# A change to a kernel

A Trainium2 kernel in raw Bass. Each change is traced through the code before it is run; then its result is given, and at the end why.

## The inputs

From the reference program:

~~~python
D_MODEL = 1024
BATCH = 1
SEQ = 256
DEPTH = 1
HEAD_DIM = 64
D_MIX = D_MODEL
N_HEADS_A = (D_MIX // 2) // HEAD_DIM
N_KV_A = 2
N_HEADS_B = (D_MIX // 2) // HEAD_DIM
DILATED_CONFIGS = ((128, 1), (512, 4), (2048, 16))
Q_BLOCK = 128
GRID_W = 64
ROPE_THETA = 10000.0
D_FF = 2816
EPS = 1e-6
NEG_INF = -1e30
A_Q = N_HEADS_A * HEAD_DIM
A_KV = N_KV_A * HEAD_DIM
B_QKV = N_HEADS_B * HEAD_DIM
QKV_COLS = A_Q + 2 * A_KV + 3 * B_QKV
QKV_SPLITS = (A_Q, A_Q + A_KV, A_Q + 2 * A_KV, A_Q + 2 * A_KV + B_QKV, A_Q + 2 * A_KV + 2 * B_QKV)
DEPTH_2 = 2
RG_WIDTH = 512
RG_HEADS = 8
RG_HEAD_DIM = RG_WIDTH // RG_HEADS
RG_CONV = 4
RG_C = 8.0
SB_HEADS = 8
SB_HEAD_DIM = 64
SB_WIDTH = SB_HEADS * SB_HEAD_DIM
SB_QBLOCK = 128
AB_IN = 2 * RG_WIDTH + 3 * SB_WIDTH
AB_MIX = RG_WIDTH + SB_WIDTH
S5_WIDTH = 512
S5_GROUP = 16
S5_GROUPS = S5_WIDTH // S5_GROUP
S5_STATE = 64
MOBA_HEADS = 4
MOBA_HEAD_DIM = 128
MOBA_WIDTH = MOBA_HEADS * MOBA_HEAD_DIM
MOBA_BLOCK = 256
MOBA_TOPK = 3
def setup_inputs(seed=0):
    out = dict(first_inputs(seed))
    for name, value in second_inputs(seed + 1).items():
        if name != "x":
            out[name + "_2"] = value
    return out
def setup_inputs(seed=0):
    import zlib
    import numpy as np
    out = dict(_drawn_inputs(seed))
    spreads = {}
    factors = {'ffn1_post_g': 3.761,
     'mix_post_g': 3.157,
     'q_norm_g': 5.809,
     'k_norm_g': 5.641,
     'ffn2_pre_g': 5.547,
     'ffn2_post_g': 7.597,
     'ab_norm_2': 8.0,
     'ab_conv_b_2': 4.82,
     'ab_gate_a_b_2': 29.134,
     'ab_gate_x_b_2': 24.065,
     'cd_norm_2': 124.736,
     'cd_lam_re_2': 64.0,
     'cd_lam_im_2': 37.76,
     'cd_log_dt_2': 45.064,
     'cd_b_re_2': 53.344,
     'cd_b_im_2': 51.032,
     'cd_c_re_2': 54.144,
     'cd_c_im_2': 52.552,
     'cd_glu_b_2': 200.0,
     'ffn_norm_2': 21.382,
     'final_norm_2': 192.588}
    for name, (base, spread) in spreads.items():
        noise = np.random.default_rng([zlib.crc32(name.encode()), seed]).standard_normal(out[name].shape)
        drawn = base * np.exp(spread * noise) if base else spread * noise
        out[name] = __import__('jax').numpy.asarray(drawn.astype(out[name].dtype))
    for name, factor in factors.items():
        out[name] = (out[name] * factor).astype(out[name].dtype)
    return out
~~~

## The kernel

This version passes the check below. Parts that the changes do not touch are left out, as marked.

~~~python
from contextlib import ExitStack
import math
import numpy as np
import concourse.bass as bass
from concourse import mybir
F32 = mybir.dt.float32
F32R = mybir.dt.float32r
ACT = mybir.ActivationFunctionType
ALU = mybir.AluOpType
AX = mybir.AxisListType
P = 128
SEQ = 256
TT = SEQ // P
D = 1024
KC = D // P
FF = 2816
FCH = FF // P
HD = 64
EPS = 1e-6
NEG = -1e30
GU = 2 * KC * P
# ... lines 22 to 32 left out
COL_GAIN = 0
# ... lines 34 to 39 left out
COL_GLUB = COL_DSKIP + 4
# ... lines 41 to 44 left out
COL_HALFPI = COL_SEL + 2
COL_EPS = COL_HALFPI + 1
N_COLS = COL_EPS + 2
# ... lines 48 to 54 stand in the diff
BOTH = (((2, 20),),) * 4
def both_at(f, i):
    return any(first <= i < end for first, end in BOTH[f])
def both_count(f, i):
    return sum(min(max((i if g == f else FCH) - first, 0), end - first) for g in range(f + 1) for first, end in BOTH[g])
ROPES = (2, 0, 1, 3, 5, 4, 6)
ROPE_AT = (0, 1, 2, 3, 4, 6, 7)
# ... lines 62 to 74 left out
FFN_ITEM = [part_base("ffn", n) for n in range(4)]
MIX_ITEM = [part_base("mix", n) for n in range(3)]
# ... lines 77 to 83 stand in the diff
class Step:
    def __init__(self, sem):
# ... lines 86 to 89 left out
    def done(self, engine):
        engine.wait_ge(self.sem, self.count)
def build(nc, a):
    with ExitStack() as ctx:
# ... lines 94 to 98 left out
        hT_both = sb("hT", [P, KC, 2, SEQ], F32R)
        hT = [hT_both[:, :, part, :] for part in range(2)]
        gu_raw = sb("gu_raw", [P, 2, GU])
        dn_raw = sb("dn_raw", [P, 2, D])
        gu = [sb("gu_" + part, [P, 2, GU], F32R) for part in ("high", "low")]
# ... lines 104 to 108 left out
        ident = sb("ident", [P, P])
# ... lines 110 to 119 left out
        ps = ctx.enter_context(nc.psum_tensor("ps", [P, 8 * 512], F32))
        def bank(i, n=1):
            return ps[:, i * 512:(i + n) * 512]
# ... lines 123 to 140 left out
        squares = scratch[:, 5632:5632 + 2048].rearrange("p (k n) -> p k n", k=4)
# ... lines 142 to 151 left out
        vA = take(TT * P).rearrange("p (t n) -> p t n", t=TT)
        vB = take(TT * 512).rearrange("p (t n) -> p t n", t=TT)
        raw = take(2 * 512).rearrange("p (r n) -> p r n", r=2)
# ... lines 155 to 171 left out
        after = at[0]
# ... lines 173 to 192 left out
        after = at[0]
# ... lines 194 to 197 left out
        st = {n: small[:, 160 + 2 * k:162 + 2 * k + 2 * (n in ("ss", "pss"))] for k, n in
# ... lines 199 to 204 left out
        s5p = {n: small[:, 182 + 16 * k:198 + 16 * k] for k, n in
               enumerate(["sin", "cos", "re1", "im1", "re2", "im2", "re3", "im3", "re4", "im4"])}
        def col(k, n=1):
            return cols[:, k:k + n]
# ... lines 209 to 214 stand in the diff
            "sq_done", "std_ready", "last_half", "half_high", "rinv_ready", "rB_psum", "rB_ready", "hT_psum", "hT_high", "hT_low",
            "gate_scaled", "gate_sum", "up_sum", "gate_rest", "up_rest", "gelu_done", "vfree",
# ... lines 217 to 223 stand in the diff
            "tables_ready", "exp_dt", "lam_e", "lam_den", "lam_rden", "lam_s", "s5_arg", "s5_trig", "s5_rden", "angles", "trig",
            "zeroed", "conv_done", "gates_done", "rg_act", "rg_q", "rg_sqrt", "rg_ix", "rg_y", "rg_high", "rg_done",
# ... lines 226 to 230 left out
        gu_loaded = [s["gu_loaded0"], s["gu_loaded1"]]
        dn_loaded = [s["dn_loaded0"], s["dn_loaded1"]]
        def loaded(item):
            return 16 * (item // 2 + 1)
# ... lines 235 to 238 left out
        PASSES = ((0, 0), (0, 1), (1, 0))
        def wait_used(engine, g):
            for f in range(4):
                if FFN_ITEM[f] <= g < FFN_ITEM[f] + FCH:
                    engine.wait_ge(s["up_ready"], FCH * f + g - FFN_ITEM[f] + 1)
            for m in range(3):
                if MIX_ITEM[m] <= g < MIX_ITEM[m] + MIX_IN[m] + MIX_OUT:
                    engine.wait_ge(s["proj_done"], UNITS[m] + g - MIX_ITEM[m] + 1)
        def wait_bank(engine, p, k):
            n = p // 2
            if p % 2 == 0:
                engine.wait_ge(*((s["ffn_bank"], 3 * n + k + 1) if k < 3 else (s["down_done"], FCH * (n + 1))))
            elif k < 2:
                engine.wait_ge(s["mix_t0"], 2 * n + k + 1)
# ... lines 253 to 264 stand in the diff
            elif m == 1:
                if j < 8:
                    engine.wait_ge(s["vfree"], j + 1)
                else:
                    engine.wait_ge(s["proj_free"], j - 5)
            elif j in (4, 7):
                engine.wait_ge(s["proj_free"], 5 if j == 4 else 6)
            else:
                engine.wait_ge(s["vfree"], 8 + (j + 1 if j < 4 else j))
        def rope_heads(r):
            return 2 if r == 2 else 4
# ... lines 276 to 287 left out
        def by_gate(buffer):
            return buffer[:, 0, :].rearrange("p (w n) -> p w n", w=2)
# ... lines 290 to 297 stand in the diff
            sp_.dma_start(ident[:, :], a["ident"]).then_inc(s["ident_loaded"], 16)
            first_item = a["wgu"][0].rearrange("p (w n) -> p w n", w=2)
            for h, arrived in enumerate(("first_loaded", "gu_loaded0")):
                hs = slice(h * 512, h * 512 + 512)
                sp_.dma_start(x[:, :, hs], a["x"][:, :, hs]).then_inc(s["x_loaded%d" % h], 16)
                sp_.dma_start(by_gate(gu_raw)[:, :, hs], first_item[:, :, hs]).then_inc(s[arrived], 16)
# ... lines 304 to 309 stand in the diff
                        u, c = first_out + (g - first_out) // 2 * 2, out_half(m, g - first_out) * 1024
                        sp_.dma_start(gu_raw[:, slot, :].rearrange("p (u n) -> p u n", u=2),
                                      a["wgu"][u:u + 2, :, c:c + 1024].rearrange("u p n -> p u n")) \
                           .then_inc(gu_loaded[slot], 16)
                        return
                sp_.dma_start(gu_raw[:, slot, :], a["wgu"][stored_at(g) if isinstance(g, int) else g]).then_inc(gu_loaded[slot], 16)
            def load_dn(d, slot, guard=True):
                if guard:
                    sp_.wait_ge(s["dn_split"], d - 1)
                sp_.dma_start(dn_raw[:, slot, :], a["wdn"][d]).then_inc(dn_loaded[slot], 16)
# ... lines 320 to 341 left out
            for name, value, t, half in (("final_act", 1, 0, 0), ("final_dve", 1, 1, 0), ("final_dve", 2, 1, 1)):
                hs = slice(half * 512, half * 512 + 512)
                sp_.wait_ge(s[name], value)
                sp_.dma_start(a["out"][:, t, hs], postw[:, t, hs]).then_inc(s["out_stored"], 16)
            sp_.wait_ge(s["out_stored"], 16 * 2 * TT)
        @block.tensor
        def _(pe):
            def transposes(n, t, h):
                for c in range(4 * h, 4 * h + 4):
                    if c % 4 == 0 and n == 0:
                        pe.wait_ge(s["x_loaded%d" % h], 16)
                    elif c % 4 == 0:
# ... lines 354 to 360 stand in the diff
                    nc.tensor.matmul(bank(b)[:, SEQ:SEQ + P], ident[:, :], ident[:, :], start=True, stop=True)
            def broadcast_rinv(k, b):
                pe.wait_ge(s["rinv_ready"], TT * (0, 2, 3, 4, 5, 6)[k] + TT)
                for t in range(TT):
                    i = nc.tensor.matmul(bank(b)[:, t * P:(t + 1) * P],
                                         st["rinv"][:, t:t + 1].broadcast_to([P, P]), ident[:, :],
# ... lines 367 to 373 stand in the diff
                else:
                    pe.wait_ge(s["gu_split"], item + 1)
                if not isinstance(G, int) or G >= 2:
                    pe.wait_ge(s["prod_done"], G - 1)
                for w in range(2):
                    if first == 0 and w == 1:
                        pe.wait_ge(s["gu_split"], item + 1)
# ... lines 381 to 469 left out
                down_end(G0 + FCH - 2)
            def project(m, v, feature, halves=range(2)):
# ... lines 472 to 478 stand in the diff
                        for pw_, px in PASSES:
                            wk = gu[pw_][:, sl, k * SEQ:(k + 1) * SEQ]
                            cut_ = slice(h * P, (h + 1) * P)
                            lhsT, rhs = ((wk[:, cut_], hT[px][:, k, :]) if feature
                                         else (hT[px][:, k, cut_], wk))
                            i = nc.tensor.matmul(unit_bank(v)[:, h * SEQ:(h + 1) * SEQ], lhsT, rhs,
                                                 start=(pw_, px, k) == (0, 0, 0),
                                                 stop=(pw_, px, k) == (1, 0, KC - 1))
                if h == 1:
                    i.then_inc(s["proj_done"], 1)
            def project_first(m, n, feature, after_three):
                item = MIX_ITEM[m]
                sl = item % 2
                pe.wait_ge(s["gu_split"], item + 1)
                for k in range(KC):
                    wait_hT(n, k)
                    if k == 3:
                        after_three()
                    for h in range(2):
                        for pw_, px in PASSES:
                            wk = gu[pw_][:, sl, k * SEQ:(k + 1) * SEQ]
                            cut_ = slice(h * P, (h + 1) * P)
                            lhsT, rhs = ((wk[:, cut_], hT[px][:, k, :]) if feature
                                         else (hT[px][:, k, cut_], wk))
                            i = nc.tensor.matmul(unit_bank(0)[:, h * SEQ:(h + 1) * SEQ], lhsT, rhs,
# ... lines 504 to 509 stand in the diff
            def rope_transposes(k):
                pe.wait_ge(s["rop_ready"], k + 1)
                if k:
                    pe.wait_ge(s["ropT_evac"], k)
                w = rope_heads(ROPES[k]) * HD
                for c in range(w // P):
                    for t in range(TT):
                        i = nc.tensor.transpose(bank(2)[:, c * SEQ + t * P:c * SEQ + (t + 1) * P],
                                                rop[:, k % 2, t * w + c * P:t * w + (c + 1) * P], ident[:, :])
                i.then_inc(s["ropT_psum"], 1)
# ... lines 520 to 604 left out
            pe.wait_ge(s["ident_loaded"], 16)
            for t in range(TT):
# ... lines 607 to 623 stand in the diff
            rope_transposes(3)
            pair_transposes(0)
            project(0, 6, False, (0,))
# ... lines 627 to 858 left out
        def _(act):
# ... lines 860 to 878 left out
            def gu_high(g):
                if g >= 2:
                    wait_used(act, g - 2)
                act.wait_ge(gu_loaded[g % 2], loaded(g))
                nc.scalar.activation(gu[0][:, g % 2, :], gu_raw[:, g % 2, :], ACT.Copy) \
                  .then_inc(s["gu_high"], 1)
            def gu_high_half(g, w):
                wait_used(act, g - 2)
                act.wait_ge(gu_loaded[g % 2], loaded(g))
# ... lines 888 to 893 stand in the diff
            def warm_sqrt():
                step.mark(nc.scalar.activation(st["warm"][:, 0:1], col(COL_HALFPI), ACT.Sqrt))
                step.done(act)
            def norm(n, tiles=range(TT)):
                for t in tiles:
                    if n == 0:
                        act.wait_ge(s["x_loaded%d" % t], 16)
                    else:
                        for half in range(2):
                            wait_x(act, n - 1, 2 * t + half)
                    nc.scalar.activation(postw[:, t, :], x[:, t, :], ACT.Square,
                                         accum_out=st["ss"][:, t:t + 1]).then_inc(s["sq_done"], 1)
                    act.wait_ge(s["sq_done"], TT * n + t + 1)
                    nc.scalar.activation(st["std"][:, t:t + 1], st["ss"][:, t:t + 1], ACT.Sqrt,
                                         scale=1.0 / D, bias=col(COL_EPS)).then_inc(s["std_ready"], 1)
            def norm_last():
# ... lines 910 to 914 left out
                nc.scalar.activation(st["std"][:, 0:1], st["ss"][:, 0:1], ACT.Sqrt,
                                     scale=1.0 / D, bias=col(COL_EPS)).then_inc(s["std_ready"], 1)
                wait_x(act, 6, 2)
                nc.scalar.activation(squares[:, 2, :], x[:, 1, 0:512], ACT.Square,
                                     accum_out=st["ss"][:, 2:3]).then_inc(s["sq_done"], 1)
                act.wait_ge(s["sq_done"], TT * N_NORM + 2)
                act.wait_ge(s["final_mean"], 1)
                nc.scalar.activation(st["std"][:, 1:2], st["ss"][:, 2:3], ACT.Sqrt,
                                     scale=1.0 / D, bias=st["mean0"][:, 0:1]).then_inc(s["std_ready"], 1)
                act.wait_ge(s["rinv_ready"], TT * N_NORM + 1)
                for k in range(2):
                    act.wait_ge(s["final_gain"], k + 1)
                    hs = slice(k * 512, k * 512 + 512)
                    nc.scalar.activation(postw[:, 0, hs], postw[:, 0, hs], ACT.Copy,
# ... lines 929 to 934 stand in the diff
                    nc.scalar.activation(hT[0][:, c, :], chunk(n, c), ACT.Copy, scale=col(COL_GAIN + n * KC + c)) \
                      .then_inc(s["hT_high"], 1)
            def ffn(f, side={}):
                base, G0 = FFN_ITEM[f], FCH * f
                def step_of(i, r=None, at=0):
                    both = both_at(f, at)
# ... lines 941 to 999 left out
            def evacuate(m, v, dst):
                act.wait_ge(s["proj_done"], UNITS[m] + v + 1)
                for t in range(TT):
                    i = nc.scalar.activation(dst[:, t, :], bank(v % 2)[:, t * SEQ:(t + 1) * SEQ], ACT.Copy,
                                             scale=st["rinv"][:, t:t + 1])
# ... lines 1005 to 1010 stand in the diff
                    act.wait_ge(s["gained"], 4 * p + t + 1)
# ... lines 1012 to 1018 stand in the diff
                t, first = k // 2, k % 2 == 0
# ... lines 1020 to 1026 stand in the diff
                    step.done(act)
                else:
                    nc.scalar.activation(st["pstd"][:, t:t + 1], st["pss"][:, k:k + 1], ACT.Sqrt, scale=1.0 / D,
                                         bias=st["pmean0"][:, t:t + 1]).then_inc(s["pstd_ready"], 1)
            def head_exps(m):
                act.wait_ge(s["max_ready"], PAIRS + m + 1)
                for t in range(TT):
                    to = probs[m][:, t * SEQ:(t + 1) * SEQ]
                    i = nc.scalar.activation(to, to, ACT.Exp, bias=stat[:, m, t:t + 1], scale=1.0,
                                             accum_out=stat[:, m, 2 + t:3 + t])
# ... lines 1037 to 1048 left out
            for k in range(4):
                if k == 2:
                    act.wait_ge(gu_loaded[0], loaded(0))
                ks = slice(k * 256, k * 256 + 256)
                nc.scalar.activation(by_gate(gu[0])[:, :, ks], by_gate(gu_raw)[:, :, ks], ACT.Copy) \
                  .then_inc(s["first_high" if k < 3 else "gu_high"], 1)
                norm_out(0, range(2 * k, 2 * k + 2))
            act.wait_ge(gu_loaded[1], loaded(1))
            for w, done in enumerate(("first_high", "gu_high")):
                nc.scalar.activation(gu[0][:, 1, w * 1024:w * 1024 + 1024], gu_raw[:, 1, w * 1024:w * 1024 + 1024],
                                     ACT.Copy).then_inc(s[done], 1)
            dn_high_first(0)
            norm(0)
            step.mark(nc.scalar.activation(st["warm"][:, 0:1], col(COL_HALFPI), ACT.Silu))
# ... lines 1063 to 1073 stand in the diff
                nc.scalar.activation(rope_dst(ROPES[k]), bank(2)[:, 0:n * SEQ]
                                     .rearrange("p (c q) -> p c q", q=SEQ), ACT.Copy) \
                  .then_inc(s["ropT_evac"], 1)
            def rope_raw(k):
                v, r = ROPE_AT[k], ROPES[k]
                if k >= 2:
                    act.wait_ge(s["rop_ready"], k - 1)
# ... lines 1081 to 1095 stand in the diff
                nc.scalar.activation(qk["std"][:, 0:nh], qk["var"][:, 0:nh], ACT.Sqrt).then_inc(s["qkstd_ready"], 1)
            def values_in(v):
                act.wait_ge(s["proj_done"], v + 1)
                c = 0 if v == 5 else SEQ
                for t in range(TT):
                    i = nc.scalar.activation(vB[:, t, c:c + SEQ], bank(v % 2)[:, t * SEQ:(t + 1) * SEQ], ACT.Copy,
                                             scale=st["rinv"][:, t:t + 1])
                i.then_inc(s["proj_free"], 1)
            def pair_exps(p):
# ... lines 1105 to 1107 left out
                for e in range(2):
                    for t in range(TT):
                        to = pair_probs[:, p % 2, 2 * SEQ * e + t * SEQ:2 * SEQ * e + (t + 1) * SEQ]
                        dense = p < PAIRS // 2
                        i = nc.scalar.activation(
                            to, bank(4 + e)[:, t * SEQ:(t + 1) * SEQ] if dense else to, ACT.Exp,
                            bias=pair_stat(p, 0)[:, e, t:t + 1], scale=HD ** -0.5 if dense else 1.0,
                            accum_out=pair_stat(p, 2)[:, e, t:t + 1])
                i.then_inc(s["p_ready"], 1)
            def pair_pT_out(p):
# ... lines 1118 to 1120 left out
                nc.scalar.activation(pair_pT[:, p % 2, :], bank(6, 2), ACT.Copy).then_inc(s["pt_ready"], 1)
            def pair_high(p):
                act.wait_ge(s["v_done"], p + 1)
# ... lines 1124 to 1138 stand in the diff
            next_high(4)
            rope_in_out(2)
# ... lines 1141 to 1223 left out
            def next_high(v):
                gu_high(MIX_ITEM[1] + v + 2)
# ... lines 1226 to 1373 left out
        def _(dve):
# ... lines 1375 to 1379 left out
            def gu_low_half(g, w):
# ... lines 1381 to 1383 left out
                if w == 1:
                    i.then_inc(s["gu_split"], 1)
# ... lines 1386 to 1388 left out
            def next_splits(f):
                dve.wait_ge(s["dn_high"], FCH * f + 1)
                nc.vector.tensor_tensor(dn[1][:, 0, :], dn_raw[:, 0, :], dn[0][:, 0, :], ALU.subtract) \
                  .then_inc(s["dn_split"], 1)
            def low_of(c, src, name, value, done, dst=hT):
# ... lines 1394 to 1407 stand in the diff
                    nc.vector.scalar_tensor_tensor(
                        hT[1][:, c, :], chunk(n, c),
                        col(COL_GAIN + n * KC + c), hT[0][:, c, :], ALU.mult, ALU.subtract) \
                      .then_inc(s["hT_low"], 1)
            def norm_final():
# ... lines 1413 to 1415 left out
                nc.vector.tensor_tensor_reduce(out=squares[:, 3, :], in0=x[:, 1, 512:], in1=x[:, 1, 512:], scale=1.0,
                                               scalar=0.0, op0=ALU.mult, op1=ALU.add,
                                               accum_out=st["ss"][:, 3:4]).then_inc(s["final_square"], 1)
# ... lines 1419 to 1428 left out
                    nc.vector.scalar_tensor_tensor(postw[:, 1, hs], x[:, 1, hs], st["rinv"][:, 1:2],
                                                   gpost[:, 1, hs], ALU.mult, ALU.mult).then_inc(s["final_dve"], 1)
# ... lines 1431 to 1512 left out
            def gained(p, k):
                t, hs = half_of(k)
                if p % 2:
                    i = nc.vector.tensor_tensor(postw[:, t, hs], bank(k), gpost[:, p % 2, hs], ALU.mult)
                else:
                    i = nc.vector.scalar_tensor_tensor(postw[:, t, hs], bank(k), st["rinv"][:, t:t + 1],
                                                       gpost[:, p % 2, hs], ALU.mult, ALU.mult)
                i.then_inc(s["gained"], 1)
            def row_factor(p, t):
                dve.wait_ge(s["pstd_ready"], TT * p + t + 1)
                step.mark(nc.vector.reciprocal(st["prinv"][:, t:t + 1], st["pstd"][:, t:t + 1]))
# ... lines 1524 to 1530 stand in the diff
                t, hs = half_of(k)
                wait_bank(dve, p, k)
                if p % 2:
                    i = nc.vector.tensor_tensor(x[:, t, hs], x[:, t, hs], bank(k), ALU.add)
                else:
# ... lines 1536 to 1543 stand in the diff
                row_factor(p, 0)
                normed_x(p, 0)
                gained(p, 1)
                row_factor(p, 1)
                normed_x(p, 2)
                normed_x(p, 1)
                norm_low(p + 1, range(2))
                gained(p, 3)
                norm_low(p + 1, range(2, 3))
                normed_x(p, 3)
                norm_low(p + 1, range(3, KC))
                norm_rows(p + 1)
# ... lines 1556 to 1576 left out
            for k in range(4):
                dve.wait_ge(*((s["first_high"], k + 1) if k < 3 else (s["gu_high"], 1)))
                ks = slice(k * 256, k * 256 + 256)
                nc.vector.tensor_tensor(by_gate(gu[1])[:, :, ks], by_gate(gu_raw)[:, :, ks], by_gate(gu[0])[:, :, ks],
                                        ALU.subtract).then_inc(s["first_low" if k < 3 else "gu_split"], 1)
# ... lines 1582 to 1584 left out
            dve.wait_ge(s["gu_high"], 2)
            gu_low_half(1, 1)
# ... lines 1587 to 1593 stand in the diff
                    nh = tab.shape[3]
                    for t in range(TT):
                        i = nc.vector.tensor_tensor(
                            tab[:, part, t, :, :],
# ... lines 1598 to 1603 stand in the diff
            dve.wait_ge(s["s5_arg"], 1)
            nc.vector.reciprocal(s5c[:, 2, :], chw[:, 4, :]).then_inc(s["s5_rden"], 1)
            def flat(tab):
                return tab.rearrange("p t h d -> p (t h d)")
            def rope_squares(k):
                w = TT * rope_heads(ROPES[k]) * HD
                src, sq = raw[:, k % 2, 0:w], kTB.rearrange("p c q -> p (c q)")[:, 0:w]
                dve.wait_ge(s["raw_ready"], k + 1)
                step.mark(nc.vector.tensor_tensor(sq, src, src, ALU.mult))
                step.done(dve)
                step.mark(nc.vector.tensor_reduce(qk["ss"][:, 0:w // HD], sq.rearrange("p (h d) -> p h d", d=HD),
                                                  AX.X, ALU.add))
                step.done(dve)
                nc.vector.tensor_scalar(qk["var"][:, 0:w // HD], qk["ss"][:, 0:w // HD], 1.0 / HD, EPS,
                                        ALU.mult, ALU.add).then_inc(s["qkvar_ready"], 1)
# ... lines 1619 to 1649 left out
            def next_low(v):
                gu_low(MIX_ITEM[0] + v + 2)
            def pair_max(p):
# ... lines 1653 to 1661 left out
                for e in range(2):
                    for t in range(TT):
                        f = 2 * SEQ * e + t * SEQ
                        step.mark(nc.vector.tensor_tensor_reduce(
                            out=pair_probs[:, p % 2, f:f + SEQ], in0=bank(4 + e)[:, t * SEQ:(t + 1) * SEQ],
                            in1=biasB[:, t, :], scale=HD ** -0.5, scalar=-3e38, op0=ALU.add, op1=ALU.max,
                            accum_out=top[:, e, t:t + 1]))
# ... lines 1669 to 1677 left out
            def pair_low(p):
                dve.wait_ge(s["o_high"], p + 1)
# ... lines 1680 to 1694 stand in the diff
            next_low(3)
            rope_sum(3)
# ... lines 1697 to 1729 left out
            pair_low(6)
            out_low(0, 0)
# ... lines 1732 to 1751 stand in the diff
            normed_x(1, 3)
            norm_low(2, range(4))
            dve.wait_ge(s["gu_high"], FFN_ITEM[1] + 2)
# ... lines 1755 to 1766 left out
            def next_low(v):
                gu_low(MIX_ITEM[1] + v + 2)
# ... lines 1769 to 2154 left out
    wgu = np.concatenate([
        ffn_gu(w["ffn1_w_gate"][0], w["ffn1_w_up"][0]),
        mix_gu([qa, qkv[:, 512:], wo]),
        ffn_gu(w["ffn2_w_gate"][0], w["ffn2_w_up"][0]),
        mix_gu([ab, w["ab_w_out_2"][0]]),
        ffn_gu(w["ffn_w_gate_2"][0], w["ffn_w_up_2"][0]),
# ... lines 2161 to 2245 left out
~~~

## The check

Each version is built for the chip and then run in the instruction-level simulator with its race detector on. The run must end, and the outputs must be finite and agree with the reference within bounds. A version can fail by a data race, a semaphore race, a deadlock, NaN or inf, wrong values, a read of memory that it has not written, or a refusal by the build. The simulator fills memory that was never written with NaN and refuses most reads of bytes that still belong to an earlier tile.

## Change 1, to the kernel above

~~~diff
--- before.py
+++ after.py
@@ -48,7 +48,7 @@
 MIX_IN = (9, 10, 8)
 MIX_OUT = 4
 PAIRS = 8
-ORDER0 = (2, 0, 1, 3, 5, 7, 4, 6, 8)
+ORDER0 = (None, None, None, None, 5, 7, 4, 6, 8)
 ORDER1 = (0, 1, 4, 6, 5, 7, 2, 3, 8, 9)
 ORDER2 = (0, 1, 2, 4, 6, 3, 5, 7)
 HEADS = 4
@@ -77,7 +77,7 @@
 N_ITEMS = FFN_ITEM[3] + FCH
 def stored_at(item):
     for m, order in enumerate((ORDER0, ORDER1, ORDER2)):
-        if 0 <= item - MIX_ITEM[m] < len(order):
+        if 0 <= item - MIX_ITEM[m] < len(order) and order[item - MIX_ITEM[m]] is not None:
             return MIX_ITEM[m] + order[item - MIX_ITEM[m]]
     return item
 UNITS = [sum(MIX_IN[:m]) + MIX_OUT * m for m in range(4)]
@@ -209,6 +209,7 @@
         def in_time(v):
             return v.rearrange("p (b s) -> p s b", b=S5_T)
         s = {n: sem(n) for n in [
+            "tile_psum", "tile_high", "tile_low", "pair_t0", "pair_half",
             "x_loaded0", "x_loaded1", "early_loaded", "s5c_loaded", "late_loaded", "ab_loaded", "cd_loaded",
             "biasM_loaded", "gu_loaded0", "gu_loaded1", "dn_loaded0", "dn_loaded1", "gpost_loaded", "gpost_ffn2", "gpost_final", "out_stored",
             "ident_loaded", "first_loaded", "first_high", "first_low", "filler_set",
@@ -217,7 +218,7 @@
             "gu_high", "gu_split", "dn_high", "dn_split",
             "gate_ready", "up_ready", "silu_ready", "prod_done", "act_high", "act_ready", "down_done",
             "ffn_bank", "mix_t0",
-            "psq_done", "pstd_ready", "gained", "x_ready", "final_square", "final_mean", "final_gain", "final_dve", "final_act",
+            "psq_done", "pstd_ready", "gained", "x_ready", "final_square", "final_mean", "post_mean", "final_gain", "final_dve", "final_act",
             "proj_done", "proj_free", "raw_ready", "qkvar_ready", "qkstd_ready", "xn_ready", "t2_ready",
             "rop_ready", "ropT_psum", "ropT_evac",
             "s_ready", "max_ready", "p_ready", "pn_ready", "pt_psum", "pt_ready", "v_done", "o_high", "o_ready",
@@ -253,12 +254,18 @@
             else:
                 engine.wait_ge(s["proj_done"], UNITS[n] + MIX_IN[n] + 2 if k == 2 else UNITS[n + 1])
         def wait_x(engine, p, k):
-            order = (0, 1, 2, 3) if p in (1, 6) else (0, 2, 1, 3)
+            order = (0, 1, 2, 3) if p in (0, 1, 6) else (0, 2, 1, 3)
             engine.wait_ge(s["x_ready"], 4 * p + order.index(k) + 1)
         def unit_bank(pos):
             return ps[:, 256:768] if pos == 0 else bank(3) if pos == 1 else bank(pos % 2)
+        def pair_of(pair, t):
+            return bank(6 * pair + t)
+        def by_pair(buffer, slot):
+            return buffer[:, slot, :].rearrange("p (u n) -> p u n", u=2)
         def wait_unit(engine, m, j):
-            if m == 0 and j in ROPE_AT:
+            if m == 0 and j == "pair 0":
+                engine.wait_ge(s["raw_ready"], 2)
+            elif m == 0 and j in ROPE_AT:
                 engine.wait_ge(s["raw_ready"], ROPE_AT.index(j) + 1)
             elif m == 0:
                 engine.wait_ge(s["proj_free"], 1 if j == 5 else 2)
@@ -290,8 +297,10 @@
         def chunk(n, c):
             return ps[:, 512 * (4 + c % 4) + c // 4 * SEQ:][:, 0:SEQ] if n in (1, 3) else \
                 ps[:, 2048 + c * SEQ:2048 + (c + 1) * SEQ]
+        def hT_base(n):
+            return KC * (n - (n > 1))
         def chunk_done(n, c):
-            return KC * n + (c if n in (1, 3) else c // 2 * 2 + 1) + 1
+            return hT_base(n) + (c if n in (1, 3) else c // 2 * 2 + 1) + 1
         block = ctx.enter_context(nc.Block())
         @block.sync
         def _(sp_):
@@ -304,6 +313,12 @@
             def load_gu(g, slot, guard=True):
                 if guard:
                     sp_.wait_ge(s["gu_split"], g - 1)
+                if isinstance(g, int) and 0 <= g - MIX_ITEM[0] < 4:
+                    u, c = MIX_ITEM[0] + (g - MIX_ITEM[0]) // 2, (g - MIX_ITEM[0]) % 2 * 1024
+                    sp_.dma_start(by_pair(gu_raw, slot),
+                                  a["wgu"][u:u + 3:2, :, c:c + 1024].rearrange("u p n -> p u n")) \
+                       .then_inc(gu_loaded[slot], 16)
+                    return
                 for m in range(3):
                     first_out = MIX_ITEM[m] + MIX_IN[m]
                     if isinstance(g, int) and first_out <= g < first_out + MIX_OUT:
@@ -354,7 +369,9 @@
                         wait_x(pe, n - 1, 2 * t + h)
                     i = nc.tensor.transpose(chunk(n, c)[:, t * P:(t + 1) * P], x[:, t, c * P:(c + 1) * P],
                                             ident[:, :])
-                    if t == 1:
+                    if n == 1:
+                        i.then_inc(s["tile_psum"], 1)
+                    elif t == 1:
                         i.then_inc(s["hT_psum"], 1)
             def fill(n, b):
                 for _ in range(n):
@@ -367,7 +384,7 @@
                                          start=True, stop=True)
                 i.then_inc(s["rB_psum"], 1)
             def wait_hT(n, k):
-                pe.wait_ge(s["hT_low"], KC * n + k + 1)
+                pe.wait_ge(s["hT_low"], hT_base(n) + k + 1)
             def gate_up(h, sl, item, G, both=False, first=None, between=None):
                 if first == 0:
                     pe.wait_ge(s["first_low"], 4)
@@ -472,7 +489,9 @@
                 item = MIX_ITEM[m] + v
                 sl = item % 2
                 pe.wait_ge(s["gu_split"], item + 1)
-                if v >= 2:
+                if (m, v) in ((0, 4), (0, 5)):
+                    wait_unit(pe, 0, "pair 0")
+                elif v >= 2:
                     wait_unit(pe, m, 0 if v < 4 else v - 2)
                 for h in halves:
                     for k in range(KC):
@@ -504,6 +523,24 @@
                                                  start=(pw_, px, k) == (0, 0, 0),
                                                  stop=(pw_, px, k) == (1, 0, KC - 1))
                 i.then_inc(s["proj_done"], 1)
+            def pair_unit(pair, q, t, ks, ready=None):
+                item = MIX_ITEM[0] + 2 * pair + q
+                for k in ks:
+                    if pair == 1 and t == 0 and q == 0 and k % 4 in (0, 2):
+                        pe.wait_ge(*((s["pair_half"], 1) if k == 0 else (s["gu_split"], item + 1)))
+                    elif k % 4 == 0:
+                        pe.wait_ge(s["gu_split"], item + 1)
+                    if ready is not None:
+                        pe.wait_ge(*ready(k))
+                    for pw_, px in PASSES:
+                        both = gu[pw_][:, item % 2, :].rearrange("p (u k n) -> p k u n", u=2, k=4)[:, k % 4]
+                        i = nc.tensor.matmul(pair_of(pair, t).rearrange("p (u n) -> p u n", u=2),
+                                             hT[px][:, k, t * P:(t + 1) * P], both,
+                                             start=(pw_, px, k) == (0, 0, 0), stop=(pw_, px, k) == (1, 0, KC - 1))
+                if t == 1:
+                    i.then_inc(s["proj_done"], 1)
+                elif ks[-1] == KC - 1:
+                    i.then_inc(s["pair_t0"], 1)
             def rest_of_x(n):
                 transposes(n, 0, 1)
                 transposes(n, 1, 1)
@@ -607,17 +644,27 @@
                 transposes(0, t, 0)
             fill(7, 1)
             ffn(0, 0, lambda: rest_of_x(0))
-            fill(5, 7)
+            def chunk_of(t):
+                return lambda k: (s["tile_low"], KC * t + k + 1)
             transposes(1, 0, 0)
-            fill(3, 7)
+            transposes(1, 0, 1)
+            fill(3, 0)
+            pair_unit(0, 0, 0, range(4), chunk_of(0))
+            pair_unit(0, 1, 0, range(4, 5), chunk_of(0))
             transposes(1, 1, 0)
-            project_first(0, 1, False, lambda: rest_of_x(1))
-            for v in range(1, 3):
-                project(0, v, False)
-            for k in range(3):
-                rope_transposes(k)
-                if k < 2:
-                    project(0, 3 + k, False)
+            pair_unit(0, 1, 0, range(5, 7), chunk_of(0))
+            transposes(1, 1, 1)
+            pair_unit(0, 1, 0, range(7, 8), chunk_of(0))
+            for q in range(2):
+                pair_unit(0, q, 1, range(4 * q, 4 * q + 4), chunk_of(1))
+            pair_unit(1, 0, 0, range(4))
+            pair_unit(1, 0, 1, range(4))
+            pair_unit(1, 1, 0, range(4, 8))
+            rope_transposes(0)
+            pair_unit(1, 1, 1, range(4, 8))
+            rope_transposes(1)
+            project(0, 4, False)
+            rope_transposes(2)
             pair_scores(0)
             project(0, 5, False)
             pair_scores(1)
@@ -888,6 +935,13 @@
                 ws = slice(w * 1024, w * 1024 + 1024)
                 nc.scalar.activation(gu[0][:, g % 2, ws], gu_raw[:, g % 2, ws], ACT.Copy) \
                   .then_inc(s["half_high" if w == 0 else "gu_high"], 1)
+            def pair_high_half(w):
+                g = MIX_ITEM[0] + 2
+                wait_used(act, g - 2)
+                act.wait_ge(gu_loaded[g % 2], loaded(g))
+                ks = slice(w * 512, w * 512 + 512)
+                nc.scalar.activation(by_pair(gu[0], g % 2)[:, :, ks], by_pair(gu_raw, g % 2)[:, :, ks], ACT.Copy) \
+                  .then_inc(s["half_high" if w == 0 else "gu_high"], 1)
             def dn_high_first(f):
                 act.wait_ge(dn_loaded[0], loaded(FCH * f))
                 nc.scalar.activation(dn[0][:, 0, :], dn_raw[:, 0, :], ACT.Copy).then_inc(s["dn_high"], 1)
@@ -929,6 +983,12 @@
                                          scale=st["rinv"][:, 0:1]).then_inc(s["final_act"], 1)
                 act.wait_ge(s["final_act"], 2)
                 act.dma_start(a["out"][:, 0, 512:], postw[:, 0, 512:]).then_inc(s["out_stored"], 16)
+            def tile_out(n, t):
+                ts_ = slice(t * P, (t + 1) * P)
+                for c in range(KC):
+                    act.wait_ge(s["tile_psum"], KC * t + c + 1)
+                    nc.scalar.activation(hT[0][:, c, ts_], chunk(n, c)[:, ts_], ACT.Copy,
+                                         scale=col(COL_GAIN + n * KC + c)).then_inc(s["tile_high"], 1)
             def norm_out(n, chunks=range(KC)):
                 for c in chunks:
                     act.wait_ge(s["hT_psum"], chunk_done(n, c))
@@ -1005,6 +1065,18 @@
                 i.then_inc(s["proj_free"], 1)
             def out_high(m, u):
                 gu_high(MIX_ITEM[m] + MIX_IN[m] + u + 2)
+            def post_ffn_square(k):
+                t = k // 2
+                wait_bank(act, 0, k)
+                if k == 1:
+                    act.wait_ge(s["gained"], 1)
+                nc.scalar.activation(squares[:, k, :], bank(k), ACT.Square, scale=st["rinv"][:, t:t + 1],
+                                     accum_out=st["pss"][:, k:k + 1]).then_inc(s["psq_done"], 1)
+                if k % 2:
+                    act.wait_ge(s["psq_done"], k + 1)
+                    act.wait_ge(s["post_mean"], t + 1)
+                    nc.scalar.activation(st["pstd"][:, t:t + 1], st["pss"][:, k:k + 1], ACT.Sqrt, scale=4.0 / D,
+                                         bias=st["pmean0"][:, t:t + 1]).then_inc(s["pstd_ready"], 1)
             def post_ffn(p):
                 for t in range(TT):
                     wait_bank(act, p, 2 * t + 1)
@@ -1012,7 +1084,7 @@
                     nc.scalar.activation(squares[:, 2 * t:2 * t + 2, :].rearrange("p k n -> p (k n)"), bank(2 * t, 2),
                                          ACT.Square, scale=st["rinv"][:, t:t + 1],
                                          accum_out=st["pss"][:, t:t + 1]).then_inc(s["psq_done"], 1)
-                    act.wait_ge(s["psq_done"], 3 * p + t + 1)
+                    act.wait_ge(s["psq_done"], 3 * p + t + 3)
                     nc.scalar.activation(st["pstd"][:, t:t + 1], st["pss"][:, t:t + 1], ACT.Sqrt,
                                          scale=4.0 / D, bias=col(COL_EPS + 1)).then_inc(s["pstd_ready"], 1)
             def post_mix_square(k):
@@ -1020,7 +1092,7 @@
                 wait_bank(act, 1, k)
                 nc.scalar.activation(squares[:, k, :], bank(k), ACT.Square,
                                      accum_out=st["pss"][:, k:k + 1]).then_inc(s["psq_done"], 1)
-                act.wait_ge(s["psq_done"], 2 + (0, 2, 1, 3)[k] + 1)
+                act.wait_ge(s["psq_done"], 4 + (0, 2, 1, 3)[k] + 1)
                 if first:
                     step.mark(nc.scalar.activation(st["pmean0"][:, t:t + 1], st["pss"][:, k:k + 1], ACT.Identity,
                                                    scale=1.0 / D, bias=col(COL_EPS)))
@@ -1063,11 +1135,11 @@
             step.done(act)
             ffn(0, {2: post_gains, 4: space_constants, 6: mix_constants, 8: first_exps})
             warm_sqrt()
-            post_ffn(0)
-            norm_out(1, range(4))
-            norm(1, (0,))
-            norm_out(1, range(4, KC))
-            norm(1, (1,))
+            for k in range(2 * TT):
+                post_ffn_square(k)
+            for t in range(TT):
+                tile_out(1, t)
+                norm(1, (t,))
             def rope_in_out(k):
                 act.wait_ge(s["ropT_psum"], k + 1)
                 n = rope_heads(ROPES[k]) // 2
@@ -1081,15 +1153,25 @@
                 act.wait_ge(s["proj_done"], v + 1)
                 w = rope_heads(r) * HD
                 src = unit_bank(v).rearrange("p (t n) -> p t n", t=TT)
-                if k == 0:
-                    act.wait_ge(s["rinv_ready"], 4)
                 for t in range(TT):
-                    if r == 2:
-                        nc.scalar.activation(vA[:, t, :], src[:, t, P:2 * P], ACT.Copy,
-                                             scale=st["rinv"][:, t:t + 1])
                     i = nc.scalar.activation(raw[:, k % 2, t * w:(t + 1) * w], src[:, t, 0:w], ACT.Copy,
                                              scale=st["rinv"][:, t:t + 1])
                 i.then_inc(s["raw_ready"], 1)
+            def pair_raw(k, t):
+                pair, r = k // 2, ROPES[k]
+                act.wait_ge(*((s["pair_t0"], pair + 1) if t == 0 else (s["proj_done"], 2 * pair + 2)))
+                if k >= 2:
+                    act.wait_ge(s["rop_ready"], k - 1)
+                if k == 0:
+                    act.wait_ge(s["rinv_ready"], 3 + t)
+                w = rope_heads(r) * HD
+                src = pair_of(pair, t)[:, SEQ * (r in (2, 3)):]
+                if r == 2:
+                    nc.scalar.activation(vA[:, t, :], src[:, P:2 * P], ACT.Copy, scale=st["rinv"][:, t:t + 1])
+                i = nc.scalar.activation(raw[:, k % 2, t * w:(t + 1) * w], src[:, 0:w], ACT.Copy,
+                                         scale=st["rinv"][:, t:t + 1])
+                if t == 1:
+                    i.then_inc(s["raw_ready"], 1)
             def rope_std(k):
                 nh = TT * rope_heads(ROPES[k])
                 act.wait_ge(s["qkvar_ready"], k + 1)
@@ -1124,15 +1206,23 @@
                 nc.scalar.activation(oT[0][:, p, :], pair_bank(p)[:, 0:SEQ], ACT.Copy).then_inc(s["o_high"], 1)
             def next_high(v):
                 gu_high(MIX_ITEM[0] + v + 2)
-            for k in range(3):
-                rope_raw(k)
-                next_high(k)
-                if k == 2:
-                    rope_in_out(0)
-                rope_std(k)
+            for w in range(2):
+                pair_high_half(w)
+            for t in range(TT):
+                for k in range(2):
+                    pair_raw(k, t)
+            next_high(1)
+            rope_std(0)
+            rope_std(1)
+            next_high(2)
+            for t in range(TT):
+                pair_raw(2, t)
+            rope_in_out(0)
+            rope_std(2)
             step.mark(nc.scalar.activation(st["warm"][:, 0:1], col(COL_HALFPI), ACT.Exp))
             step.done(act)
-            rope_raw(3)
+            for t in range(TT):
+                pair_raw(3, t)
             next_high(3)
             rope_in_out(1)
             rope_raw(4)
@@ -1394,14 +1484,22 @@
                 dve.wait_ge(s[name], value)
                 nc.vector.tensor_tensor(dst[1][:, c, :], src, dst[0][:, c, :], ALU.subtract) \
                   .then_inc(s[done], 1)
-            def norm_rows(n):
-                for t in range(TT):
+            def norm_rows(n, tiles=range(TT)):
+                for t in tiles:
                     dve.wait_ge(s["std_ready"], TT * n + t + 1)
                     nc.vector.reciprocal(st["rinv"][:, t:t + 1], st["std"][:, t:t + 1]).then_inc(s["rinv_ready"], 1)
             def row_scale(k, b):
                 dve.wait_ge(s["rB_psum"], k + 1)
                 nc.vector.tensor_copy(rB[:, :], bank(b)[:, 0:SEQ]).then_inc(s["rB_ready"], 1)
                 dve.wait_ge(s["rB_ready"], k + 1)
+            def tile_low(n, t, chunks):
+                ts_ = slice(t * P, (t + 1) * P)
+                for c in chunks:
+                    dve.wait_ge(s["tile_high"], KC * t + c + 1)
+                    nc.vector.scalar_tensor_tensor(
+                        hT[1][:, c, ts_], chunk(n, c)[:, ts_],
+                        col(COL_GAIN + n * KC + c), hT[0][:, c, ts_], ALU.mult, ALU.subtract) \
+                      .then_inc(s["tile_low"], 1)
             def norm_low(n, chunks=range(KC)):
                 for c in chunks:
                     dve.wait_ge(s["hT_high"], chunk_done(n, c))
@@ -1524,7 +1622,7 @@
                 step.done(dve)
             def normed_x(p, k):
                 t, hs = half_of(k)
-                dve.wait_ge(s["gained"], 4 * p + (0, 2, 1, 3)[k] + 1)
+                dve.wait_ge(s["gained"], 4 * p + (1, 0, 2, 3)[k] + 1 if p == 0 else 4 * p + (0, 2, 1, 3)[k] + 1)
                 nc.vector.scalar_tensor_tensor(x[:, t, hs], postw[:, t, hs], st["prinv"][:, t:t + 1], x[:, t, hs],
                                                ALU.mult, ALU.add).then_inc(s["x_ready"], 1)
             def plain_x(p, k):
@@ -1536,8 +1634,33 @@
                     i = nc.vector.scalar_tensor_tensor(x[:, t, hs], bank(k), st["rinv"][:, t:t + 1], x[:, t, hs],
                                                        ALU.mult, ALU.add)
                 i.then_inc(s["x_ready"], 1)
+            def post_mean(t):
+                dve.wait_ge(s["psq_done"], 2 * t + 1)
+                nc.vector.tensor_scalar(st["pmean0"][:, t:t + 1], st["pss"][:, 2 * t:2 * t + 1], 4.0 / D, 4 * EPS,
+                                        ALU.mult, ALU.add).then_inc(s["post_mean"], 1)
+            def after_first_ffn():
+                dve.wait_ge(s["gpost_loaded"], 32)
+                wait_bank(dve, 0, 1)
+                gained(0, 1)
+                post_mean(0)
+                gained(0, 0)
+                row_factor(0, 0)
+                normed_x(0, 0)
+                normed_x(0, 1)
+                post_mean(1)
+                gained(0, 2)
+                tile_low(1, 0, range(2))
+                dve.wait_ge(s["psq_done"], 4)
+                gained(0, 3)
+                row_factor(0, 1)
+                normed_x(0, 2)
+                tile_low(1, 0, range(2, 4))
+                normed_x(0, 3)
+                tile_low(1, 0, range(4, KC))
+                norm_rows(1, (0,))
+                tile_low(1, 1, range(KC))
             def after_ffn(p):
-                dve.wait_ge(s["gpost_loaded"], 32) if p == 0 else dve.wait_ge(s["gpost_ffn2"], 16)
+                dve.wait_ge(s["gpost_ffn2"], 16)
                 for k in (0, 2):
                     wait_bank(dve, p, k)
                     gained(p, k)
@@ -1587,7 +1710,7 @@
             next_splits(0)
             norm_rows(0)
             ffn(0)
-            after_ffn(0)
+            after_first_ffn()
             dve.wait_ge(s["late_loaded"], 64)
             for tab, g in ((rope_q, 0), (rope_k, 2)):
                 for part in range(2):
@@ -1598,6 +1721,15 @@
                             axial[:, part, t, :].unsqueeze(1).broadcast_to([P, nh, HD]),
                             qkg[:, g + part, :].unsqueeze(1).broadcast_to([P, nh, HD]), ALU.mult)
             i.then_inc(s["tables_ready"], 1)
+            norm_rows(1, (1,))
+            for w, (name, value, done) in enumerate((("half_high", 1, "pair_half"),
+                                                     ("gu_high", MIX_ITEM[0] + 3, "gu_split"))):
+                dve.wait_ge(s[name], value)
+                ks = slice(w * 512, w * 512 + 512)
+                nc.vector.tensor_tensor(by_pair(gu[1], MIX_ITEM[0] % 2)[:, :, ks],
+                                        by_pair(gu_raw, MIX_ITEM[0] % 2)[:, :, ks],
+                                        by_pair(gu[0], MIX_ITEM[0] % 2)[:, :, ks],
+                                        ALU.subtract).then_inc(s[done], 1)
             dve.wait_ge(s["tables_ready"], 1)
             dve.wait_ge(s["lam_den"], 1)
             nc.vector.reciprocal(lam["den"], lam["den"]).then_inc(s["lam_rden"], 1)
@@ -1680,15 +1812,14 @@
                 nc.vector.tensor_tensor(oT[1][:, p, :], pair_bank(p)[:, 0:SEQ], oT[0][:, p, :], ALU.subtract) \
                   .then_inc(s["o_ready"], 1)
             rope_squares(0)
-            next_low(0)
+            next_low(1)
             rope_turn(0)
             rope_squares(1)
             rope_sum(0)
-            next_low(1)
             rope_turn(1)
-            rope_squares(2)
             rope_sum(1)
             next_low(2)
+            rope_squares(2)
             rope_turn(2)
             rope_sum(2)
             rope_turn(3)
@@ -1732,20 +1863,20 @@
             pair_low(7)
             out_low(0, 1)
             dve.wait_ge(s["gpost_loaded"], 32)
-            dve.wait_ge(s["psq_done"], 3)
+            dve.wait_ge(s["psq_done"], 5)
             gained(1, 0)
-            dve.wait_ge(s["psq_done"], 4)
+            dve.wait_ge(s["psq_done"], 6)
             gained(1, 2)
-            dve.wait_ge(s["half_high"], 1)
+            dve.wait_ge(s["half_high"], 2)
             gu_low_half(FFN_ITEM[1], 0)
             dve.wait_ge(s["gu_high"], FFN_ITEM[1] + 1)
             gu_low_half(FFN_ITEM[1], 1)
-            dve.wait_ge(s["psq_done"], 5)
+            dve.wait_ge(s["psq_done"], 7)
             gained(1, 1)
             row_factor(1, 0)
             normed_x(1, 0)
             normed_x(1, 1)
-            dve.wait_ge(s["psq_done"], 6)
+            dve.wait_ge(s["psq_done"], 8)
             gained(1, 3)
             row_factor(1, 1)
             normed_x(1, 2)
~~~

### Trace

1. Hunks in order.
- ORDER0 gets four `None`s and `stored_at` skips them. New semaphores are tile_psum/high/low, pair_t0, pair_half and post_mean.
- `wait_x` order for p=0 becomes 0,1,2,3. New `pair_of` gives banks 0,1 and 6,7. `by_pair` and `wait_unit("pair 0")` are added.
- `hT_base` drops norm 1 from the hT_* counts. `load_gu` loads two half units for items MIX+0..3.
- `transposes` increments tile_psum for n=1. `pair_unit` and a new PE order replace `project_first(0, ...)`.
- ACT: `pair_high_half`, `tile_out`, `post_ffn_square`, `pair_raw`, shifted psq_done values, new rope order.
- DVE: `tile_low`, `post_mean`, `after_first_ffn`, pair splits, half_high 2, psq_done 5..8.

2. Do the weights match? Pair 0 has u=MIX+0, and slice `u:u+3:2` takes stored 0 and 2; pair 1 takes 1 and 3. `c` = 0 or 1024 selects k 0..3 or 4..7. `pair_raw` k=0 has r=2 and reads offset 256 of pair 0 (stored 2). k=1, r=0 reads offset 0; k=2, r=1 reads pair 1 offset 0; k=3, r=3 reads pair 1 offset 256. All match. Item 4 still maps to stored 5.

3. Post norm counts. Squares k=0..3 give psq_done 1..4. Mix 0 adds four (5..8), and `post_ffn(2)` waits 3*2+t+3 = 9, 10. `post_mean` writes 4/D*pss[2t]+4*EPS before the Sqrt that uses it as bias. `normed_x(0,k)` waits for gained 2, 1, 3, 4, matching the issue order 1,0,2,3. These agree.

4. Banks 0..3 between ACT and DVE. `gained(0,1)` reads bank 1 while ACT squares bank 0; square 1 waits for gained 1. `gained(0,0)` follows psq_done 1, `gained(0,2)` follows 3, and `gained(0,3)` follows 4. Even read against read in one bank is ordered here.

5. `fill(3, 0)` and `pair_unit(0,...)` write banks 0 and 1. PE has seen x_ready 2, which follows gained 2 and pstd_ready 1 (psq_done 2), so both banks are free.

6. hT counts. For n=2 `hT_base` is 8 and for n=3 it is 16; norm 1 no longer increments hT_psum/high/low. The printed waits are consistent. hT slices for norm 1 overwrite operands of FFN 0 whose matmuls precede the transposes on PE, and matmuls complete in order.

7. proj_done: calls (0,0,1), (0,1,1), (1,0,1), (1,1,1) give 1..4. pair_t0 increments at `range(7, 8)` and at (1,1,0), giving 1 and 2. `pair_raw` waits pair_t0 1 and 2 and proj_done 2 and 4. project(0,4) and (0,5) reuse banks 0,1 after raw_ready 2. Banks 6,7 are overwritten by pair 1 only after tile_low 16, since (0,1,1) waits 8+7+1.

8. Deadlock? ACT runs half splits, pair_raw 0/1, item MIX+3 high, std 0, std 1, MIX+4 high, pair_raw 2. DVE runs squares 0, MIX+3 low, turn 0, squares 1, sum 0, turn 1, sum 1, MIX+4 low, squares 2. pair_raw(2,1) needs proj_done 4, which needs rope_transposes(0), which needs rop_ready 1 from sum 0. rope_transposes(1) needs ropT_evac 1, after pair_raw(2). Nothing circular. half_high is 1 for the pair and 2 for FFN 1, which the waits reflect.

9. Now banks 4..7 in norm 1. `chunk(1, c)` is bank 4+c%4, column c//4*256, plus t*128. Chunks 0 and 4 share bank 4, for both tiles. Before the change `after_three` held chunks 4..7 back until hT_low of chunk 3, so PE wrote no bank that ACT or DVE was reading. That closure leaves with `project_first(0, ...)`. What replaces it?

10. First trip: `transposes(1, 0, 0)` raises tile_psum 1..4. `transposes(1, 0, 1)` waits only for x_ready 2 and writes chunk 4 into bank 4, columns 256..383. ACT `tile_out(1,0)` c=0 waits only for tile_psum 1 and reads bank 4, columns 0..127. No wait of PE names tile_high or tile_low here, and ACT does not wait for tile_psum 5. The two accesses are unordered in one bank and all four quadrants.

11. Middle trip: `pair_unit(0, 1, 0, range(4, 5), ...)` waits for tile_low 5. Then `transposes(1, 1, 0)` (x_ready 3) writes chunk 1 of tile 1 into bank 5 while DVE `tile_low` c=5, reading bank 5, is signalled only by tile_low 6. Likewise c=6 in bank 6 and c=7 in bank 7. PE does not wait for those.

12. Last trip: `transposes(1, 1, 1)` follows tile_low 7 and x_ready 4 and writes banks 4..7, while ACT `tile_out(1,1)` c=0..3 reads the same banks after tile_psum 9..12. DVE's low of chunk 7 in bank 7 is also only tile_low 8. ACT chunk 4 against DVE chunk 0 in bank 4 is unordered too.

13. Do the bytes overlap? No: columns 0, 128, 256 and 384 are distinct. The Trainium skill's PSUM page says that two engines in the same bank and quadrant collide whichever address they touch, and that guarding goes by bank × quadrant. Only relative speed could keep these apart: PE spends three 512-column matmuls per k between transposes, which may separate some pairs in time, but no semaphore does.

14. Weighing: values, counts, weights and slots agree, and no cycle appears. The fault met first is the unordered PE write of chunk 4 against the ACT read of chunk 0 in bank 4, repeated in the second tile's transposes. A detector that orders accesses by bank is forecast to report it; one that sees only overlapping bytes or actual simultaneity could let it through. The forecast is a data race of the bank kind.

Verdict before the run: it fails with a data race (chance of passing: 42 in 100).

### Result

The version failed with a data race.

~~~text
PsumBankConflict: PSUM bank conflict (core 0): Activation READ(ps) and the earlier PE WRITE(ps) both use PSUM bank 4, partitions 0-31, and nothing orders them: the earlier instruction is PE instruction #1072 and engine Activation is only synchronized with PE instructions through #1068.
Prior Instruction I-789 :  PE Matmult wait:S[x_ready]>=2 out=[dt.float32@ps_set+2304:[[4096, 128], [1, 128]]] in=[dt.float32@ident_set:[[128, 128], [1, 128]], dt.float32@x_set+512:[[2048, 128], [1, 128]]] start_tensor_calc=True stop_tensor_calc=True is_transpose=True tile_size=(128, 128) tile_position=(0, 0)  update:S[tile_psum]++1
Current Instruction I-4847 : ACT Activation wait:S[tile_psum]>=1 out=[dt.float32r@hT_set:[[4096, 128], [1, 128]]] in=[dt.float32@ps_set+2048:[[4096, 128], [1, 128]], 0, dt.float32@cols_set+8:[[149, 128], [1, 1]], 0] func=ActivationFunctionType.Copy  update:S[tile_high]++1
~~~

## Why change 1 failed

Another version passed the same check. Against the failing version:

~~~diff
--- before.py
+++ after.py
@@ -259,7 +259,9 @@
         def unit_bank(pos):
             return ps[:, 256:768] if pos == 0 else bank(3) if pos == 1 else bank(pos % 2)
         def pair_of(pair, t):
-            return bank(6 * pair + t)
+            return bank(2 + 4 * pair + t)
+        def tile_chunk(t, c):
+            return (bank(4 + c) if c < 4 else bank(c % 2)[:, c // 2 % 2 * P:])[:, 0:P]
         def by_pair(buffer, slot):
             return buffer[:, slot, :].rearrange("p (u n) -> p u n", u=2)
         def wait_unit(engine, m, j):
@@ -367,8 +369,8 @@
                         pe.wait_ge(s["x_loaded%d" % h], 16)
                     elif c % 4 == 0:
                         wait_x(pe, n - 1, 2 * t + h)
-                    i = nc.tensor.transpose(chunk(n, c)[:, t * P:(t + 1) * P], x[:, t, c * P:(c + 1) * P],
-                                            ident[:, :])
+                    to = tile_chunk(t, c) if n == 1 else chunk(n, c)[:, t * P:(t + 1) * P]
+                    i = nc.tensor.transpose(to, x[:, t, c * P:(c + 1) * P], ident[:, :])
                     if n == 1:
                         i.then_inc(s["tile_psum"], 1)
                     elif t == 1:
@@ -646,13 +648,15 @@
             ffn(0, 0, lambda: rest_of_x(0))
             def chunk_of(t):
                 return lambda k: (s["tile_low"], KC * t + k + 1)
+            fill(3, 7)
             transposes(1, 0, 0)
             transposes(1, 0, 1)
-            fill(3, 0)
+            pe.wait_ge(s["gained"], 3)
             pair_unit(0, 0, 0, range(4), chunk_of(0))
             pair_unit(0, 1, 0, range(4, 5), chunk_of(0))
             transposes(1, 1, 0)
             pair_unit(0, 1, 0, range(5, 7), chunk_of(0))
+            pe.wait_ge(s["tile_low"], KC)
             transposes(1, 1, 1)
             pair_unit(0, 1, 0, range(7, 8), chunk_of(0))
             for q in range(2):
@@ -986,8 +990,10 @@
             def tile_out(n, t):
                 ts_ = slice(t * P, (t + 1) * P)
                 for c in range(KC):
-                    act.wait_ge(s["tile_psum"], KC * t + c + 1)
-                    nc.scalar.activation(hT[0][:, c, ts_], chunk(n, c)[:, ts_], ACT.Copy,
+                    act.wait_ge(s["tile_psum"], KC * t + (c + 1 if c < 4 else KC))
+                    if c >= 6:
+                        act.wait_ge(s["tile_low"], KC * t + c - 1)
+                    nc.scalar.activation(hT[0][:, c, ts_], tile_chunk(t, c), ACT.Copy,
                                          scale=col(COL_GAIN + n * KC + c)).then_inc(s["tile_high"], 1)
             def norm_out(n, chunks=range(KC)):
                 for c in chunks:
@@ -1497,7 +1503,7 @@
                 for c in chunks:
                     dve.wait_ge(s["tile_high"], KC * t + c + 1)
                     nc.vector.scalar_tensor_tensor(
-                        hT[1][:, c, ts_], chunk(n, c)[:, ts_],
+                        hT[1][:, c, ts_], tile_chunk(t, c),
                         col(COL_GAIN + n * KC + c), hT[0][:, c, ts_], ALU.mult, ALU.subtract) \
                       .then_inc(s["tile_low"], 1)
             def norm_low(n, chunks=range(KC)):
~~~

`chunk(1, c)` puts chunks 0 and 4 in bank 4. `transposes(1, 0, 1)` waits only for `x_ready` 2, then writes chunk 4 at element 2304 (bank 4, column 256). ACT `tile_out` reads chunk 0 at element 2048 after `tile_psum` 1. The wait on `tile_psum` 1 covers only the first transpose (#1068), and chunk 4 is the fifth (#1072), so nothing orders this read with the fifth transpose's write. The bytes differ, but the checker works by bank and quadrant.

Previously `project_first` called `after_three` after `wait_hT(n, 3)`, so chunks 4..7 were written only after the first four had been read.

The repair cures it. `tile_chunk` moves chunks 4..7 to banks 0 and 1. ACT waits for `KC * t + KC` before chunk 4 and for `tile_low` before chunks 6 and 7. PE waits for `tile_low` 8 before `transposes(1, 1, 1)`. `pair_of` moves pair 0 to banks 2 and 3: `gained` 3 frees bank 2, and bank 3 is written only after the `x_ready` 3 wait of `transposes(1, 1, 0)`, which follows `gained(0, 3)`. The fill goes to bank 7.

The rule is the message's, and the Trainium skill's PSUM page states it too: TensorE writing and ScalarE reading one bank × quadrant at once raises `PSUM_COLLISION`, with wrong read data, even for disjoint columns. A chip is exposed whenever the accesses overlap; not run there.

The trace in hindsight. Step 10 decided it and named exactly the reported pair: chunk 4 written at columns 256..383 against the chunk 0 read in bank 4. The result settles the doubt of steps 13 and 14: between two engines in PSUM, the detector orders accesses by bank and quadrant, not by bytes. The further pairs of steps 11 and 12 were not reported, since the run stopped first. The passing version has none of them: chunks 5..7 leave banks 5..7, `tile_low` 8 precedes `transposes(1, 1, 1)`, and ACT's chunk 4 no longer shares bank 4 with DVE's chunk 0.

To carry over. When a change splits a step into finer pieces with their own semaphores, list which pieces share a PSUM bank and quadrant, and check that every two accesses to it by different engines are ordered, the write after the reader or the reader after the write, reads against reads included, whatever the columns.
